# A change to a kernel

A Trainium2 kernel in Tile. Each change is traced through the code before it is run; then its result is given, and at the end why.

## The inputs

From the reference program:

~~~python
D_MODEL = 1024
BATCH = 1
SEQ = 256
DEPTH = 1
CHUNK = 64
HG_HEADS = 8
HG_DK = 64
HG_DV = 64
HG_WIDTH = HG_HEADS * HG_DK
CONV_WIDTH = 512
CONV_K = 3
N_BRANCH = 2
PEER_HEADS = 8
PEER_NKEYS = 128
PEER_N = PEER_NKEYS * PEER_NKEYS
PEER_QDIM = 256
PEER_HALF = PEER_QDIM // 2
PEER_TOPK = 16
PEER_BLOCK = 128
EPS = 1e-6
IN_SPLITS = [HG_WIDTH] * 4 + [CONV_WIDTH] * 3 + [N_BRANCH * D_MODEL]
IN_COLS = sum(IN_SPLITS)
DEPTH_2 = 2
HEAD_DIM = 64
SB_HEADS = 8
SB_WIDTH = SB_HEADS * HEAD_DIM
POOL_WINDOWS = (2, 4, 8, 16)
POOL_WIDTH = D_MODEL // 2
POOL_GROUP = POOL_WIDTH // len(POOL_WINDOWS)
EVEN_IN = 3 * SB_WIDTH + POOL_WIDTH
EVEN_MIX = SB_WIDTH + POOL_WIDTH
MOBA_HEADS = D_MODEL // HEAD_DIM
MOBA_WIDTH = MOBA_HEADS * HEAD_DIM
MOBA_BLOCK = 256
MOBA_TOPK = 3
MOBA_QCHUNK = 16
Q_BLOCK = 128
D_FF = 2816
N_EVEN = (DEPTH_2 + 1) // 2
N_ODD = DEPTH_2 // 2
RMS_EPS = 1e-6
_drawn_inputs = setup_inputs
def setup_inputs(seed=0):
    out = dict(first_inputs(seed))
    for name, value in second_inputs(seed + 1).items():
        if name != "x":
            out[name + "_2"] = value
    return out
def setup_inputs(seed=0):
    import zlib
    import numpy as np
    out = dict(_drawn_inputs(seed))
    spreads = {}
    factors = {'hg_lb_logits': 3.942, 'hg_out_norm_g': 3.575, 'norm_ffn_g': 2.842}
    for name, (base, spread) in spreads.items():
        noise = np.random.default_rng([zlib.crc32(name.encode()), seed]).standard_normal(out[name].shape)
        drawn = base * np.exp(spread * noise) if base else spread * noise
        out[name] = __import__('jax').numpy.asarray(drawn.astype(out[name].dtype))
    for name, factor in factors.items():
        out[name] = (out[name] * factor).astype(out[name].dtype)
    return out
~~~

## The kernel

This version passes the check below. Parts that the changes do not touch are left out, as marked.

~~~python
from contextlib import ExitStack
import numpy as np
import concourse.bacc as bacc
import concourse.bass as bass
import concourse.tile as tile
from concourse import mybir
from concourse.bass_utils import run_bass_kernel_spmd
F32 = mybir.dt.float32
F32R = mybir.dt.float32r
I32 = mybir.dt.int32
U32 = mybir.dt.uint32
U8 = mybir.dt.uint8
AF = mybir.ActivationFunctionType
# ... lines 14 to 20 stand in the diff
KD = D // P
EPS = 1e-6
CB = 8
LEVELS = (4, 8, 16, 32)
BASE = 4
# ... lines 26 to 33 stand in the diff
GAINS = ("norm_mix_g", "norm_ffn_g", "norm_ffn1_2_0", "norm_mix_2_0", "norm_ffn2_2_0",
         "norm_ffn1_2_1", "norm_mix_2_1", "norm_ffn2_2_1", "norm_final_2", "norm_final_g")
VCOLS = {n: i * KD for i, n in enumerate(GAINS)}
_c = len(GAINS) * KD
for _n, _w in (("lb", 8), ("hg_g", 4), ("conv", 12), ("pscale", 4)):
# ... lines 39 to 41 left out
class Net:
    def __init__(self, tc, A, out):
        self.tc, self.nc, self.A, self.out = tc, tc.nc, A, out
        self.order = []
        self.raws, self.his, self.los = {}, {}, {}
        self.c = -1
# ... lines 48 to 56 stand in the diff
            return
        self.raws[i] = self.rawp.tile([P, CB * P], F32, name="raw")
        self.nc.sync.dma_start(self.raws[i], self.A["w"][i])
    def split_hi(self, i):
        if i in self.his or i >= NCHUNK:
            return
        self.load_chunk(i)
        self.his[i] = self.hip.tile([P, CB * P], F32R, name="whi")
        self.nc.scalar.copy(self.his[i], self.raws[i])
    def split_lo(self, i):
# ... lines 67 to 73 stand in the diff
            self.pre(c)
        for i in range(c, c + self.NHI):
            self.split_hi(i)
            self.split_lo(i - 1 if c else i)
        for i in range(c + self.NHI, c + self.NLO + self.NRAW):
# ... lines 79 to 86 stand in the diff
            while s[2] > 0:
                cost = next(s[0], "end")
                if cost == "end":
                    self.sides.remove(s)
                    break
# ... lines 92 to 97 left out
    def hook(self, c, fn):
        self.hooks.append((c, fn))
    def side(self, g, n=1):
        self.sides.append([g, n, 0])
    def drain_sides(self):
        for s in self.sides:
            for _ in s[0]:
                pass
        self.sides = []
# ... lines 107 to 120 left out
        mm(out, wh, xh, start=start, stop=False, skip_group_check=True)
        mm(out, wh, xl, start=False, stop=False, skip_group_check=True)
        mm(out, wl, xh, start=False, stop=stop, skip_group_check=True)
    def pair(self, specs, xh=None, xl=None, nk=KD, pool=None):
        xh = self.xh if xh is None else xh
        xl = self.xl if xl is None else xl
        ps = (pool or self.acc).tile([P, 2, T], F32, name="acc" if pool is None else "sm")
# ... lines 128 to 132 left out
    def tokmajor(self, name, m):
        mm = self.nc.tensor.matmul
        pss = [self.acc.tile([P, 512], F32, name="acc") for _ in range(2)]
        for k in range(KD):
            wh, wl = self.blk(name, k, m, 4)
            for t in range(2):
                xh = self.xh[:, k, t * P:(t + 1) * P]
# ... lines 140 to 144 left out
    def units(self, us):
        for mm, ev in us:
# ... lines 147 to 149 left out
            self.waiting.append(lambda ps=ps, ev=ev: ev(ps))
            if self.norm_pending and self.c - self.first_c < 4:
                continue
            if self.norm_pending:
# ... lines 154 to 156 left out
                def step():
# ... lines 158 to 167 left out
        self.waiting = []
# ... lines 169 to 177 left out
    def stat_k(self, k):
# ... lines 179 to 186 left out
        elif k == 0:
            self.ssum = self.sqp.tile([P, T], F32, name="ssum", bufs=1)
            nc.scalar.activation(self.ssum, xk, AF.Square)
        else:
            sq = self.sqp.tile([P, T], F32, name="sq")
            nc.scalar.activation(sq, xk, AF.Square)
            nc.gpsimd.tensor_tensor(self.ssum, self.ssum, sq, op=ALU.add)
    def rsqrt_a(self, v, w, scale, mul=None):
# ... lines 195 to 197 left out
        nc.vector.tensor_scalar(a, v, scale, EPS if mul is None else 0.0, op0=ALU.mult, op1=ALU.add)
# ... lines 199 to 213 left out
        ps = self.sm.tile([P, 512], F32, name="sm")
# ... lines 215 to 239 left out
    def norm_bcast(self):
        nc = self.nc
        ps = self.sm.tile([P, 2, T], F32, name="sm")
# ... lines 243 to 248 left out
        if self.Rc1 is not None:
            r1 = self.sqp.tile([P, T], F32, name="r1", bufs=1)
            nc.vector.tensor_copy(r1, ps[:, 1, :])
            def rescale():
                for k in range(KD):
                    nc.vector.scalar_tensor_tensor(self.x[:, k, :], self.x[:, k, :], self.gmid[:, k:k + 1],
                                                   r1, op0=ALU.mult, op1=ALU.mult)
# ... lines 256 to 258 left out
        self.nc.vector.tensor_tensor(out, ps, self.R2, op=ALU.mult)
    def split(self, hi, lo, src):
        self.nc.scalar.copy(hi, src)
        self.nc.vector.tensor_tensor(lo, src, hi, op=ALU.subtract)
# ... lines 263 to 283 left out
    def finish_last(self, i, alpha):
        nc = self.nc
        V, S = nc.vector, nc.scalar
# ... lines 287 to 297 left out
        self.last = [self.sqp.tile([P, T], F32, name=n, bufs=1) for n in ("r1", "R")]
# ... lines 299 to 304 left out
    def final(self):
        nc = self.nc
        V, S, G, mm = nc.vector, nc.scalar, nc.gpsimd, nc.tensor.matmul
        ps = self.sm.tile([P, 512], F32, name="sm")
# ... lines 309 to 314 left out
        ps = self.sm.tile([P, 2, T], F32, name="sm")
        self.bcast(ps[:, 0, :], r)
        R = self.sqp.tile([P, T], F32, name="R", bufs=1)
        V.tensor_copy(R, ps[:, 0, :])
        for i in range(4):
            s = slice(2 * i, 2 * i + 2)
            if i < 3:
                V.tensor_tensor(self.x[:, s, :], self.x[:, s, :],
                                R[:, None, :].to_broadcast([P, 2, T]), op=ALU.mult)
            else:
                for k in (6, 7):
                    G.tensor_tensor(self.x[:, k, :], self.x[:, k, :], R, op=ALU.mult)
            o = self.out[2 * i * P:(2 * i + 2) * P, :].rearrange("(k p) t -> p k t", p=P)
            (nc.sync if i < 3 else nc.scalar).dma_start(o, self.x[:, s, :])
    def out_tail(self, name, ks, sl, first, alpha, gcol):
        for i in range(KD // 2):
            for j, k in enumerate(ks):
                for m in (2 * i, 2 * i + 1):
                    self.acc_mm(name, k, m, sl(k), first and j == 0, j == len(ks) - 1)
            self.finish(i, alpha, gcol)
    def run(self, first=0, last=99):
        nc, tc = self.nc, self.tc
        pool = tc.tile_pool
        with pool(name="base", bufs=1) as base, pool(name="sqp", bufs=2) as self.sqp, \
                pool(name="small", bufs=2) as self.small, \
# ... lines 340 to 346 stand in the diff
            self.x = base.tile([P, KD, T], F32, name="x")
            self.xh = base.tile([P, KD, T], F32R, name="xh")
            self.xl = base.tile([P, KD, T], F32R, name="xl")
            self.vec = base.tile([P, NV], F32, name="vec")
# ... lines 351 to 357 stand in the diff
            for i in range(self.NRAW):
                if i > 2:
                    self.load_chunk(i)
                    continue
                self.raws[i] = self.rawp.tile([P, CB * P], F32, name="raw")
                for j in range(2):
                    if i < 2:
                        k = slice(4 * i + 2 * j, 4 * i + 2 * j + 2)
# ... lines 366 to 372 stand in the diff
            nc.vector.memset(self.hsel, 0.0)
            nc.vector.memset(self.hsel[0:64, 0:1], 1.0)
            nc.vector.memset(self.hsel[64:128, 1:2], 1.0)
            for i in range(self.NHI):
                if i > 2:
                    self.split_hi(i)
                    continue
                self.his[i] = self.hip.tile([P, CB * P], F32R, name="whi")
                self.los[i] = self.lop.tile([P, CB * P], F32R, name="wlo")
                for j in range(2):
                    if i < 2:
                        for k in (4 * i + 2 * j, 4 * i + 2 * j + 1):
                            self.norm_k(k, self.gain(GAINS[first]))
                    h = slice(j * hw, j * hw + hw)
                    nc.scalar.copy(self.his[i][:, h], self.raws[i][:, h])
                    nc.vector.tensor_tensor(self.los[i][:, h], self.raws[i][:, h], self.his[i][:, h],
                                            op=ALU.subtract)
            self.norm_pending, self.first_c = True, 1
            for c in range(4):
                for k in (2 * c, 2 * c + 1):
                    self.hook(c, lambda k=k: self.stat_k(k))
            lb = self.lower_bound(base)
            self.hook(4, lambda: next(lb, None))
            self.hook(5, lambda: next(lb, None))
            self.gmid = self.gain("norm_final_g")
            self.gnext = base.tile([P, KD], F32, name="gnext")
            nc.gpsimd.tensor_tensor(self.gnext, self.gmid, self.gain("norm_ffn1_2_0"), op=ALU.mult)
            stages = [
                lambda g: self.mixer1(g), lambda g: self.peer(g),
                lambda g: self.ffn("a0", g), lambda g: self.even(g), lambda g: self.ffn("b0", g),
                lambda g: self.ffn("a1", g), lambda g: self.odd(g), lambda g: self.ffn("b1", g)]
            for i, st in enumerate(stages):
                if i > last:
                    break
                if i < first:
# ... lines 408 to 410 left out
            if last < 90:
                for _ in self.norm_steps():
                    pass
                self.drain_sides()
                for k in range(KD):
                    nc.sync.dma_start(self.out[k * P:(k + 1) * P, :], self.x[:, k, :])
                return
# ... lines 418 to 429 stand in the diff
                self.tc.tile_pool(name="ffa" + tag, bufs=8) as ap:
            ah = {}
            def ev(f, ps):
                gu = wp.tile([P, 2, T], F32, name="gu")
                self.mulR(gu, ps)
# ... lines 435 to 437 left out
                def high():
                    nc.vector.tensor_tensor(s, s, gu[:, 1, :], op=ALU.mult)
                    nc.scalar.copy(hi, s)
                def low():
                    nc.vector.tensor_tensor(lo, s, hi, op=ALU.subtract)
# ... lines 443 to 446 left out
                else:
                    self.hook(self.c + 1, high)
                    self.hook(self.c + 2, low)
            def down(k):
                for m in range(KD):
                    self.acc_mm("down" + tag, k, m, ah[k], k == 0, False)
            tail = 4
            nxt = 0
            for f in range(FF):
# ... lines 456 to 458 left out
                while nxt < min(f - 2, FF - tail - 1) and nxt in ah:
# ... lines 460 to 463 left out
            while nxt < FF - tail:
                down(nxt)
                nxt += 1
            self.out_tail("down" + tag, range(FF - tail, FF), lambda k: ah[k], False, 0.5, gcol)
    def mixer1(self, gcol):
        nc = self.nc
        V, S = nc.vector, nc.scalar
        with self.tc.tile_pool(name="m1", bufs=1) as p1, self.tc.tile_pool(name="m1t", bufs=2) as tp:
            ctx = ExitStack()
            ph = ctx.enter_context(self.tc.tile_pool(name="m1h", bufs=1))
            inner = ExitStack()
            pe = inner.enter_context(self.tc.tile_pool(name="m1e", bufs=2))
            big = lambda n, d=F32, f=4, p=p1: p.tile([P, f, T], d, name=n)
            pr, su, kk, qq = (big(n, p=ph) for n in ("pr", "su", "kk", "qq"))
            v = p1.tile([P, 2, 512], F32, name="v")
            gates = big("gates", F32, 16)
            hg, cbt = big("hg"), big("cb")
            u = p1.tile([P, 4, T + 2], F32, name="u")
# ... lines 482 to 490 stand in the diff
            def ev_f(i, ps):
                s = slice(2 * i, 2 * i + 2)
                self.mulR(pr[:, s, :], ps)
                nc.scalar.activation(pr[:, s, :], pr[:, s, :], AF.Sigmoid)
                yield
                for c in (2 * i, 2 * i + 1):
                    V.tensor_scalar(pr[:, c, :], pr[:, c, :], self.lbt[:, 1, c:c + 1],
                                    self.lbt[:, 0, c:c + 1], op0=ALU.mult, op1=ALU.add)
                yield
                V.tensor_scalar(kk[:, s, :], pr[:, s, :], -1.0, 1.0, op0=ALU.mult, op1=ALU.add)
# ... lines 501 to 506 left out
            def ev_v(ps):
                for t in range(2):
                    nc.scalar.activation(v[:, t, :], ps[t], AF.Copy, scale=self.Rc[:, t:t + 1])
# ... lines 510 to 555 left out
            self.drain_sides()
# ... lines 557 to 576 left out
        nc, V = self.nc, self.nc.vector
# ... lines 578 to 590 left out
    def hgrn(self, ph, qp, E, pr, su, kk, qq, v, masks, oT, hg, late, outs):
        nc = self.nc
        V, S, G, mm = nc.vector, nc.scalar, nc.gpsimd, nc.tensor.matmul
        cols = 4 * T
        flat = lambda t: t.rearrange("p a t -> p (a t)")
# ... lines 596 to 598 left out
        maskf = E[:, 0].rearrange("p a t -> p (a t)")[:, 0:(len(LEVELS) + 1) * P]
# ... lines 600 to 640 left out
        def two_banks(shape):
            return [self.sm.tile(shape, F32, name="sm") for _ in range(2)]
# ... lines 643 to 673 left out
        for li, c in enumerate(levels):
# ... lines 675 to 681 left out
            elif c == 64:
                for t in range(2):
                    ps = two_banks([P, 4, 64])
                    for h in range(8):
                        r = rows_of(qk, h)[:, t * P:(t + 1) * P]
                        mm(ps[h % 2][0:64, h // 2, :], r[:, 0:64], r[:, 64:128], start=True, stop=True,
                           skip_group_check=True)
# ... lines 689 to 692 left out
            else:
                ps = two_banks([P, 4, P])
                for h in range(8):
                    r = rows_of(qk, h)
                    mm(ps[h % 2][:, h // 2, :], r[:, 0:P], r[:, P:T], start=True, stop=True,
                       skip_group_check=True)
# ... lines 699 to 703 left out
            ps = self.sm.tile([P, 512], F32, name="sm")
# ... lines 705 to 713 left out
        ps = self.sm.tile([P, 512], F32, name="sm")
        for t in range(2):
            for i in range(4):
                c = t * 8 + 2 * i
                mm(ps[:, c:c + 2], ssq[:, i, t * P:(t + 1) * P], self.hsel, start=True, stop=True,
                   skip_group_check=True)
# ... lines 720 to 724 left out
        S.copy(rx, r[:, :, None].to_broadcast([P, 16, 64]))
# ... lines 726 to 730 left out
        for h in range(2):
            ps = self.sm.tile([P, 2, T], F32, name="sm")
            for j in range(2):
                for t in range(2):
                    c = t * 8 + 2 * (2 * h + j)
                    mm(ps[:, j, t * P:(t + 1) * P], rx[:, c:c + 2, :].rearrange("p a b -> p (a b)"),
                       self.ident, start=True, stop=True, skip_group_check=True)
            s = slice(2 * h, 2 * h + 2)
            V.tensor_tensor(oT[:, s, :], oT[:, s, :], ps, op=ALU.mult)
            S.copy(yah[:, s, :], oT[:, s, :])
            yield 1.3
            V.tensor_tensor(yal[:, s, :], oT[:, s, :], yah[:, s, :], op=ALU.subtract)
# ... lines 743 to 773 stand in the diff
                def score():
                    p2 = self.sm.tile([P, 2, 2, NKEYS], F32, name="sm")
                    for t in range(2):
# ... lines 777 to 793 stand in the diff
                for k in range(KD):
# ... lines 795 to 826 stand in the diff
                    S.copy(ws[j][0], acts[:, j, :])
            def lo(j):
                if j < NKEYS:
                    V.tensor_tensor(ws[j][1], acts[:, j, :], ws[j][0], op=ALU.subtract)
            def pre(c):
                if c - c0 + 1 not in ws:
# ... lines 833 to 854 stand in the diff
            def tail(i, js):
                for j in js:
                    for m in (2 * i, 2 * i + 1):
                        self.acc_mm("V", j, m, ws[j], j == 0, j == NKEYS - 1)
            n = NKEYS
            for j in range(n - tl):
                for i in range(4):
                    tail(i, [j])
            assert self.ready == n - 1
            self.pre = self.post = None
            self.sqs, gcol = acts[:, 8:24, :].rearrange("p (k c) t -> p k c t", c=2), self.gnext
            tail(0, range(n - 4, n))
            self.finish(0, 1.0, gcol)
            tail(1, range(n - 4, n))
            self.finish(1, 1.0, gcol)
            tail(3, range(n - 4, n - 2))
            tail(2, range(n - 4, n))
# ... lines 872 to 968 stand in the diff
        with self.tc.tile_pool(name="ev", bufs=1) as p1, self.tc.tile_pool(name="evt", bufs=2) as tp:
            big = lambda n, d=F32, f=4: p1.tile([P, f, T], d, name=n)
            v = p1.tile([P, 2, 512], F32, name="v")
            qk = [p1.tile([P, 2, T], F32, name=f"qk{i}") for i in range(4)]
            tri = p1.tile([P, 2, P], F32, name="tri")
            inv = big("inv")
            def consts():
                nc.sync.dma_start(tri, self.A["tri"])
                nc.sync.dma_start(inv, self.A["inv"])
                nc.scalar.preload_act_table_set("natural_log_exp_and_others")
            self.hook(self.c + 4, consts)
            u = p1.tile([P, 4, T + 16], F32, name="u")
            w1, w2 = p1.tile([P, T + 16], F32, name="w1"), p1.tile([P, T + 16], F32, name="w2")
# ... lines 982 to 985 left out
            oh, ol = big("oh", F32R), big("ol", F32R)
# ... lines 987 to 999 left out
            def attn(i):
                zs, ws = [], []
# ... lines 1002 to 1004 left out
                    z = self.sm.tile([P, 512], F32, name="sm")
# ... lines 1006 to 1018 left out
                for j in range(2):
# ... lines 1020 to 1022 left out
                    mm(z[:, T:T + P], tri[:, 0, :], w[:, T:T + P], start=False, stop=True,
                       skip_group_check=True)
# ... lines 1025 to 1028 left out
                o = self.sm.tile([P, 512], F32, name="sm")
# ... lines 1030 to 1040 left out
            def pooling(i):
                for g in (2 * i, 2 * i + 1):
                    src, bufs = u[:, g, :], [w1, w2]
                    for s in range(g + 1):
# ... lines 1045 to 1047 left out
                        src = d
# ... lines 1049 to 1082 left out
            self.drain_sides()
            self.out_tail("ew_out", range(4), sl, False, 1.0, gcol)
    def odd(self, gcol):
        nc = self.nc
        V, S, G, mm = nc.vector, nc.scalar, nc.gpsimd, nc.tensor.matmul
        with self.tc.tile_pool(name="od", bufs=1) as p1, self.tc.tile_pool(name="odt", bufs=2) as tp:
# ... lines 1089 to 1091 left out
            oh, ol = (p1.tile([P, 8, T], F32R, name=n) for n in ("oh", "ol"))
            def consts():
                nc.sync.dma_start(dist, self.A["dist"])
                nc.scalar.preload_act_table_set("natural_log_exp_and_others")
            self.hook(self.c + 4, consts)
            def ev_v(i):
                def f(ps):
                    for t in range(2):
                        S.activation(v[i][:, t, :], ps[t], AF.Copy, scale=self.Rc[:, t:t + 1])
# ... lines 1101 to 1104 left out
            def attn(i):
                ws, sts = [], []
# ... lines 1107 to 1110 left out
                    z = self.sm.tile([P, 512], F32, name="sm")
# ... lines 1112 to 1123 left out
                for w, st in zip(ws, sts):
                    for t, s in sl2:
                        S.activation(w[:, s], w[:, s], AF.Exp, bias=st[:, 2 + t:3 + t], scale=0.125,
                                     accum_out=st[:, 4 + t:5 + t])
# ... lines 1128 to 1135 left out
                    z = self.sm.tile([P, 512], F32, name="sm")
# ... lines 1137 to 1141 left out
                o = self.sm.tile([P, 512], F32, name="sm")
                for j in range(2):
                    h = 2 * i + j
                    w, vv, vs = ws[j], v[h // 8], slice((h % 8) * 64, (h % 8) * 64 + 64)
# ... lines 1146 to 1157 left out
            self.drain_sides()
# ... lines 1159 to 1176 left out
def weights_of(i, order):
    src = sources({n: np.asarray(a) for n, a in i.items()})
    w = np.zeros((NCHUNK, P, CB, P), np.float32)
    for n, (name, k, m) in enumerate(order):
        w[n // CB, :, n % CB, :] = src[name](k, m)
    return w.reshape(NCHUNK, P, CB * P)
def arrays_of(i):
    i = {n: np.asarray(a) for n, a in i.items()}
    A = {"x": np.ascontiguousarray(i["x"][0].T.reshape(KD, P, T).transpose(1, 0, 2))}
    cols = lambda v: np.ascontiguousarray(v.reshape(-1, P).T)
    g = {"norm_mix_g": i["norm_mix_g"][0], "norm_ffn_g": i["norm_ffn_g"][0], "norm_final_g": i["norm_final_g"], "norm_final_2": i["norm_final_2"]}
    for n in ("norm_ffn1_2", "norm_mix_2", "norm_ffn2_2"):
        for l in range(2):
            g[f"{n}_{l}"] = i[n][l]
    vec = np.concatenate([cols(g[n]) for n in GAINS]
                         + [cols(i["hg_lb_logits"][0]), cols(i["hg_lb_logits"][1]), cols(i["hg_out_norm_g"][0])]
                         + [cols(i["conv_w"][0][k]) for k in range(3)]
                         + [cols(i["even_pool_scale_2"][0])], axis=1)
    A["vec"] = np.ascontiguousarray(vec)
    keys = np.stack([i["peer_keys1"][0], i["peer_keys2"][0]], axis=1)
    A["keys"] = np.ascontiguousarray(keys.transpose(3, 0, 1, 2))
    p, c = np.arange(P)[:, None], np.arange(P)[None, :]
# ... lines 1199 to 1206 stand in the diff
    t = np.concatenate([np.broadcast_to(p, (P, P)), np.broadcast_to(p + P, (P, T))], axis=1)
    s = np.concatenate([np.broadcast_to(c, (P, P)), np.broadcast_to(np.arange(T), (P, T))], axis=1)
    A["dist"] = np.where(s <= t, t - s, 1e30).astype(np.float32)
# ... lines 1210 to 1222 stand in the diff
    arrays["w"] = weights_of(inputs, net.order)
    r = run_bass_kernel_spmd(nc, [{"in_" + n: a for n, a in arrays.items()}], core_ids=[0])
    return np.ascontiguousarray(r.results[0]["out_0_dram"].T)[None]
~~~

## The check

Each version is built for the chip and then run in the instruction-level simulator with its race detector on. The run must end, and the outputs must be finite and agree with the reference within bounds. A version can fail by a data race, a semaphore race, a deadlock, NaN or inf, wrong values, a read of memory that it has not written, or a refusal by the build. The simulator fills memory that was never written with NaN and refuses most reads of bytes that still belong to an earlier tile. Tile gives a tile its slot at its first write; tiles of one tag take their slots in the order in which the code first writes them, while other ready work may be reordered; a deadlock over slots is found when the kernel is built. The race detector takes semaphore waits and drains, with what follows from them, as order. Queue order serves between TensorE's matmuls and transposes, except in the row-tile case below; on another engine it does not order a compute instruction's write after an earlier compute instruction's read, whatever the distance. It also counts as data races, when nothing orders them, two engines on one PSUM bank and 32-partition quadrant, reads included; two matmuls from different row tiles of one tiling mode into one bank and quadrant; and two Pool instructions in which different Q7 cores both read or both write the same 16 partitions, the cores being counted from each operand's start partition. A wait on an engine's compute instruction covers its earlier compute instructions. Most reads of SBUF or PSUM bytes last written under another tensor's name are refused, padding included.

## Change 1, to the kernel above

~~~diff
--- before.py
+++ after.py
@@ -14,7 +14,6 @@
 ALU = mybir.AluOpType
 AX = mybir.AxisListType
 PSUM = bass.MemoryType.PSUM
-DRAM = bass.MemoryType.DRAM
 P = 128
 D = 1024
 T = 256
@@ -26,8 +25,8 @@
 NKEYS = 128
 PH = 8
 TOPK = 16
-NZ = 32
-TK = 1.2
+GROUP = 4
+STAGES = 3
 FF = 22
 NBLOCKS = 5220
 NCHUNK = -(-NBLOCKS // CB)
@@ -48,9 +47,9 @@
         self.hooks = []
         self.sides = []
         self.norm_pending, self.norm_wait, self.waiting, self.first_c = False, False, [], None
-        self.nz = 0
         self.sqs = None
         self.pre = self.post = None
+        self.share = False
     NRAW, NHI, NLO = 5, 4, 3
     def load_chunk(self, i):
         if i in self.raws or i >= NCHUNK:
@@ -67,7 +66,8 @@
         if i in self.los or i >= NCHUNK:
             return
         self.los[i] = self.lop.tile([P, CB * P], F32R, name="wlo")
-        self.nc.vector.tensor_tensor(self.los[i], self.raws[i], self.his[i], op=ALU.subtract)
+        e = self.nc.gpsimd if self.share and i % 2 else self.nc.vector
+        e.tensor_tensor(self.los[i], self.raws[i], self.his[i], op=ALU.subtract)
     def boundary(self, c):
         self.c = c
         if self.pre:
@@ -79,8 +79,6 @@
             self.load_chunk(i)
         if self.post:
             self.post(c)
-        if self.nz < NZ and c >= 4:
-            self.zero_fill()
         self.run_hooks(c)
         for s in list(self.sides):
             s[2] += s[1]
@@ -340,7 +338,6 @@
                 pool(name="rawp", bufs=self.NRAW) as self.rawp, \
                 pool(name="hip", bufs=self.NHI) as self.hip, \
                 pool(name="lop", bufs=self.NLO) as self.lop, \
-                pool(name="dram", bufs=1, space=DRAM) as dram, \
                 pool(name="accp", bufs=4, space=PSUM) as self.acc, \
                 pool(name="smp", bufs=4, space=PSUM) as self.sm:
             A = self.A
@@ -351,7 +348,6 @@
             self.ident = base.tile([P, P], F32, name="ident")
             self.ones = base.tile([P, 1], F32, name="ones")
             self.mhalf = base.tile([P, 16], F32, name="mhalf")
-            self.G = dram.tile([NKEYS * NKEYS * T, 1], F32, name="G")
             nc.scalar.dma_start(self.vec, A["vec"])
             nc.scalar.preload_act_table_set("natural_log_exp_and_others")
             hw = CB * P // 2
@@ -366,7 +362,7 @@
                         nc.sync.dma_start(self.x[:, k, :], A["x"][:, k, :])
                     h = slice(j * hw, j * hw + hw)
                     nc.sync.dma_start(self.raws[i][:, h], A["w"][i][:, h])
-            nc.gpsimd.dma_start(self.ident, A["ident"])
+            nc.scalar.dma_start(self.ident, A["ident"])
             nc.vector.memset(self.ones, 1.0)
             nc.vector.memset(self.mhalf, -0.5)
             self.hsel = base.tile([P, 2], F32, name="hsel")
@@ -418,12 +414,6 @@
             self.final()
     def gain(self, name):
         return self.vec[:, VCOLS[name]:VCOLS[name] + KD]
-    def zero_fill(self):
-        n = NKEYS * NKEYS * T // NZ
-        g = self.G.rearrange("(a p r c) o -> a p r (c o)", a=NZ, p=P, c=256)
-        r = n // (P * 256)
-        self.nc.sync.dma_start(g[self.nz], self.zero[:, None, :].to_broadcast([P, r, 256]))
-        self.nz += 1
     def ffn(self, tag, gcol):
         nc = self.nc
         with self.tc.tile_pool(name="ffn" + tag, bufs=3) as wp, \
@@ -482,9 +472,7 @@
             masks = p1.tile([P, len(LEVELS) + 1, P], U8, name="masks")
             E = pe.tile([P, len(LEVELS) + 4, 4, T], F32, name="E", bufs=1)
             maskf = E[:, 0].rearrange("p a t -> p (a t)")[:, 0:(len(LEVELS) + 1) * P]
-            nc.gpsimd.dma_start(maskf.rearrange("p (l s) -> p l s", s=P), self.A["masks"])
-            self.zero = p1.tile([P, 256], F32, name="zero")
-            nc.gpsimd.memset(self.zero, 0.0)
+            nc.sync.dma_start(maskf.rearrange("p (l s) -> p l s", s=P), self.A["masks"])
             nc.gpsimd.memset(u[:, :, 0:2], 0.0)
             def vt(n):
                 return tp.tile([P, 2, T], F32, name=n)
@@ -743,31 +731,34 @@
     def peer(self, gcol):
         nc = self.nc
         V, S, mm = nc.vector, nc.scalar, nc.tensor.matmul
-        with self.tc.tile_pool(name="pe", bufs=1) as p1:
-            acts = p1.tile([P, NKEYS, T], F32, name="acts")
-            tail = acts.rearrange("p j t -> p (j t)")
-            self.top = NKEYS * T
-            def carve(n, dt=F32):
-                self.top -= n
-                a = tail[:, self.top:self.top + n]
-                return a if dt == F32 else a.bitcast(dt)
-            sc = carve(PH * 4 * NKEYS).rearrange("p (h t s n) -> p h t s n", h=PH, t=2, s=2)
-            topk = self.topk(carve, sc)
-            next(topk)
-            live = self.top // T
-            keys = carve(PH * 2 * NKEYS).rearrange("p (h s n) -> p h s n", h=PH, s=2)
+        with self.tc.tile_pool(name="pe", bufs=1) as p1, self.tc.tile_pool(name="peh", bufs=2) as hp:
+            acts = self.acts = p1.tile([P, NKEYS, T], F32, name="acts")
+            self.iota = p1.tile([P, NKEYS], F32, name="iota")
+            self.hot, self.p1 = hp, p1
+            flat = acts.rearrange("p j t -> p (j t)")
+            top = [NKEYS]
+            def rows(n):
+                top[0] -= n
+                return top[0]
+            r = {n: rows(k) for n, k in (("sc", 16), ("val", 2), ("idx", 2), ("idf", 2), ("ab", 2), ("sel", 2),
+                                         ("ts", 1), ("pos", 1), ("gate", 1), ("s2", 1), ("bit", 4), ("cand", 8),
+                                         ("cand2", 1))}
+            live = top[0]
+            kr, qr, xr = rows(8), rows(6), rows(8)
+            keys = flat[:, kr * T:(kr + 8) * T].rearrange("p (h s n) -> p h s n", h=PH, s=2)
             self.hook(self.c + 3, lambda: nc.sync.dma_start(keys, self.A["keys"]))
-            qv = [carve(2 * T).rearrange("p (s t) -> p s t", s=2) for _ in range(3)]
-            xn = carve(KD * T).rearrange("p (k t) -> p k t", k=KD)
+            self.hook(self.c + 4, lambda: nc.sync.dma_start(self.iota, self.A["iota"]))
+            qv = [acts[:, qr + 2 * i:qr + 2 * i + 2, :] for i in range(3)]
+            xn = acts[:, xr:xr + 8, :]
             def normed():
                 for k in range(KD):
                     g = VCOLS["norm_ffn_g"] + k
                     V.scalar_tensor_tensor(xn[:, k, :], self.x[:, k, :], self.vec[:, g:g + 1], self.R,
                                            op0=ALU.mult, op1=ALU.mult)
-                    yield 0.33
-            assert self.nz == NZ
-            while self.nz < NZ:
-                self.zero_fill()
+                    yield 0.5
+            self.share = True
+            self.scored, self.trs = 0, []
+            self.passed, self.done = 0, 0
             def ev(h, ps):
                 q = qv[h % 3]
                 self.mulR(q, ps)
@@ -777,17 +768,28 @@
                         for s in range(2):
                             mm(p2[:, t, s, :], q[:, s, t * P:(t + 1) * P], keys[:, h, s, :], start=True,
                                stop=True, skip_group_check=True)
-                    S.copy(sc[:, h], p2)
+                    d = acts[:, r["sc"] + 2 * h:r["sc"] + 2 * h + 2, :]
+                    S.copy(d.rearrange("p s (t n) -> p t s n", t=2), p2)
+                    self.scored = h + 1
                 self.hook(self.c + 2, score)
                 if h == 0:
-                    self.side(normed(), 0.6)
-                    self.hook(self.c + 2, lambda: self.side(topk, TK))
+                    self.side(normed(), 0.8)
+                    self.hook(self.c + 2, lambda: self.side(self.select(r), 2.0))
             us = self.pairs([(("wq", 2 * h), ("wq", 2 * h + 1)) for h in range(PH)], ev)
             self.units(us[:-1])
             ps = us[-1][0]()
             for k in range(KD):
                 self.split(self.xh[:, k, :], self.xl[:, k, :], xn[:, k, :])
             us[-1][1](ps)
+            def gelu(j, ps):
+                d, n = acts[:, j - 1:j + 1, :], GROUP * self.passed
+                if n < T:
+                    S.activation(d[:, :, n:], ps[:, :, n:], AF.Gelu)
+                if n:
+                    t = hp.tile([P, 2, T], F32, name="ge", bufs=1)
+                    S.activation(t[:, :, :n], ps[:, :, :n], AF.Gelu)
+                    V.tensor_tensor(d[:, :, :n], d[:, :, :n], t[:, :, :n], op=ALU.mult)
+                self.done = j + 1
             for j in range(NKEYS):
                 if j % 2 == 0:
                     ps = self.acc.tile([P, 2, T], F32, name="acc")
@@ -795,32 +797,13 @@
                     self.mm3(ps[:, j % 2, :], "U", k, j, self.xh[:, k, :], self.xl[:, k, :],
                              k == 0 and j % 2 == 0, k == KD - 1)
                 if j == live:
-                    self.drain_sides()
-                if j % 2 == 1:
-                    def gelu(j=j, ps=ps):
-                        S.activation(acts[:, j - 1:j + 1, :], ps, AF.Gelu)
-                    if j < NKEYS - 1:
-                        gelu()
-            gv = self.G.rearrange("(j p t) o -> p j (t o)", p=P, t=T)
-            gt, ws, tl = {}, {}, 4
-            def gload(q):
-                if q >= NKEYS // 4:
-                    return
-                src = gv[:, 4 * q:4 * q + 4, :]
-                if q == 0:
-                    bufs = [self.sqp.tile([P, T], F32, name=n, bufs=b)
-                            for n, b in (("sq", 2), ("sq", 2), ("ssum", 1), ("r1", 1))]
-                    for i in range(4):
-                        nc.gpsimd.dma_start(bufs[i], src[:, i, :])
-                        gt[i] = bufs[i]
-                    return
-                buf = self.xh[:, 4:8, :].bitcast(F32) if q == 1 else acts[:, 4 * q - 8:4 * q - 4, :]
-                nc.gpsimd.dma_start(buf, src)
-                for i in range(4):
-                    gt[4 * q + i] = buf[:, i, :]
-            def weigh(j):
-                if j < NKEYS:
-                    V.tensor_tensor(acts[:, j, :], acts[:, j, :], gt[j], op=ALU.mult)
+                    assert self.passed, "the rows of the selection are still in use"
+                if j % 2 == 1 and j < NKEYS - 1:
+                    gelu(j, ps)
+            self.drain_sides()
+            assert self.passed == T // GROUP
+            self.share = False
+            ws, tl = {}, 4
             def hi(j):
                 if j < NKEYS:
                     ws[j] = (self.xh[:, j % 8, :], self.xl[:, j % 8, :])
@@ -833,22 +816,15 @@
                     hi(c - c0 + 1)
             def post(c):
                 j = c - c0
-                if j % 4 == 3:
-                    gload(j // 4 + 2)
                 while self.ready < min(j + 1 + max(0, j - 119), NKEYS - 1):
                     self.ready += 1
                     if self.ready not in ws:
                         hi(self.ready)
                     lo(self.ready)
-                    weigh(self.ready + 1)
             self.ready = 0
-            gload(0)
-            weigh(0)
-            weigh(1)
             hi(0)
             lo(0)
-            gelu()
-            gload(1)
+            gelu(NKEYS - 1, ps)
             c0 = len(self.order) // CB
             self.pre, self.post = pre, post
             self.open_acc()
@@ -872,97 +848,146 @@
             self.finish(2, 1.0, gcol)
             tail(3, range(n - 2, n))
             self.finish(3, 1.0, gcol)
-    def topk(self, carve, sc):
-        nc, tc = self.nc, self.tc
+    def select(self, r):
+        nc = self.nc
         V, S = nc.vector, nc.scalar
-        iot = carve(16)
-        tok = carve(2)
-        def consts():
-            nc.sync.dma_start(iot, self.A["iota"])
-            nc.sync.dma_start(tok, self.A["tok"])
-        self.hook(self.c + 4, consts)
-        adr = carve(PH * 2 * TOPK, I32).rearrange("p (h t k) -> p h t k", h=PH, t=2)
-        gat = carve(PH * 2 * TOPK).rearrange("p (h t k) -> p h t k", h=PH, t=2)
-        NB = 2
-        val = [carve(64).rearrange("p (t s k) -> p t s k", t=2, s=2) for _ in range(NB)]
-        idx = [carve(64, U32).rearrange("p (t s k) -> p t s k", t=2, s=2) for _ in range(NB)]
-        idf = [carve(64).rearrange("p (t s k) -> p t s k", t=2, s=2) for _ in range(NB)]
-        s2 = carve(4 * NKEYS).rearrange("p (t s n) -> p t s n", t=2, s=2)
-        cand = [carve(512).rearrange("p (t n) -> p t n", t=2) for _ in range(NB)]
-        cand2 = carve(512).rearrange("p (t n) -> p t n", t=2)
-        ts = [carve(32).rearrange("p (t k) -> p t k", t=2) for _ in range(NB)]
-        pos = [carve(32, U32).rearrange("p (t k) -> p t k", t=2) for _ in range(NB)]
-        ab = carve(64, U32).rearrange("p (t s k) -> p t s k", t=2, s=2)
-        abf = carve(64).rearrange("p (t s k) -> p t s k", t=2, s=2)
-        oh = carve(1024).rearrange("p (x k n) -> p x k n", x=4, k=TOPK)
-        sel = carve(64).rearrange("p (t s k) -> p t s k", t=2, s=2)
-        sm_ = carve(8)
-        af = carve(32).rearrange("p (t k) -> p t k", t=2)
-        yield 0
-        for h in range(PH):
-            b = h % NB
-            for t in range(2):
+        acts, iota = self.acts, self.iota
+        H16 = PH * TOPK
+        for t in range(2):
+            half = slice(t * P, t * P + P)
+            def row(n, i=0, dt=F32):
+                a = acts[:, r[n] + i, half]
+                return a if dt == F32 else a.bitcast(dt)
+            def heads(a):
+                return a.rearrange("p (h k) -> p h k", h=PH)
+            s2, c2 = row("s2"), row("cand2")
+            val, idx = [row("val", s) for s in range(2)], [row("idx", s, U32) for s in range(2)]
+            ts, pos = row("ts"), row("pos", 0, U32)
+            for h in range(PH):
+                while h >= self.scored:
+                    yield 100.0
                 for s in range(2):
-                    src, tmp = sc[:, h, t, s, :], s2[:, t, s, :]
-                    vv, ii = val[b][:, t, s, :], idx[b][:, t, s, :]
+                    src = row("sc", 2 * h + s)
+                    vv, ii = val[s][:, h * 16:h * 16 + 16], idx[s][:, h * 16:h * 16 + 16]
                     V.max(vv[:, 0:8], src)
                     V.max_index(ii[:, 0:8], vv[:, 0:8], src)
-                    yield 0.42
-                    V.match_replace(out=tmp, in_to_replace=vv[:, 0:8], in_values=src, imm_value=-3e38)
-                    V.max(vv[:, 8:16], tmp)
-                    V.max_index(ii[:, 8:16], vv[:, 8:16], tmp)
-                    yield 0.63
-            V.tensor_copy(idf[b], idx[b])
-            for t in range(2):
-                c3 = cand[b][:, t, :].rearrange("p (a c) -> p a c", a=TOPK)
-                V.tensor_tensor(c3, val[b][:, t, 0, :, None].to_broadcast([P, TOPK, TOPK]),
-                                val[b][:, t, 1, None, :].to_broadcast([P, TOPK, TOPK]), op=ALU.add)
-                vv, ii = ts[b][:, t, :], pos[b][:, t, :]
-                V.max(vv[:, 0:8], cand[b][:, t, :])
+                    yield 0.68
+                    V.match_replace(out=s2, in_to_replace=vv[:, 0:8], in_values=src, imm_value=-3e38)
+                    V.max(vv[:, 8:16], s2)
+                    V.max_index(ii[:, 8:16], vv[:, 8:16], s2)
+                    yield 1.02
+            a4, b4 = heads(val[0]), heads(val[1])
+            cr = acts[:, r["cand"]:r["cand"] + PH, half]
+            for k in range(5):
+                na, nb = (1 << k, 16 >> k) if k < 4 else (1, 1)
+                a0 = (1 << k) - 1
+                V.tensor_tensor(cr[:, :, 16 * k:16 * k + na * nb].rearrange("p h (a b) -> p h a b", a=na),
+                                a4[:, :, a0:a0 + na, None].to_broadcast([P, PH, na, nb]),
+                                b4[:, :, None, 0:nb].to_broadcast([P, PH, na, nb]), op=ALU.add)
+                if k % 2:
+                    yield 0.6
+            for h in range(PH):
+                c = cr[:, h, 0:65]
+                vv, ii = ts[:, h * 16:h * 16 + 16], pos[:, h * 16:h * 16 + 16]
+                V.max(vv[:, 0:8], c)
+                V.max_index(ii[:, 0:8], vv[:, 0:8], c)
+                V.match_replace(out=c2[:, 0:65], in_to_replace=vv[:, 0:8], in_values=c, imm_value=-3e38)
+                yield 0.83
+                V.max(vv[:, 8:16], c2[:, 0:65])
+                V.max_index(ii[:, 8:16], vv[:, 8:16], c2[:, 0:65])
+                yield 0.53
+            bk, bq, br, bs = (row("bit", i, U32) for i in range(4))
+            f = [row("bit", i) for i in range(4)]
+            ab = [row("ab", s) for s in range(2)]
+            V.tensor_scalar(bk, pos, 4, None, op0=ALU.logical_shift_right)
+            V.tensor_scalar(bq, pos, 15, None, op0=ALU.bitwise_and)
+            V.tensor_scalar(br, bk, -1.0, 4.0, op0=ALU.mult, op1=ALU.add)
+            V.tensor_tensor(bs, bq, br, op=ALU.logical_shift_right)
+            yield 0.9
+            V.tensor_copy(ab[0], bs)
+            V.tensor_tensor(bs, bs, br, op=ALU.logical_shift_left)
+            V.tensor_tensor(ab[1], bq, bs, op=ALU.subtract)
+            yield 0.8
+            V.memset(bs, 1)
+            V.tensor_tensor(br, bs, bk, op=ALU.logical_shift_left)
+            V.tensor_copy(f[1], br)
+            V.scalar_tensor_tensor(ab[0], f[1], -1.0, ab[0], op0=ALU.add, op1=ALU.add)
+            yield 0.9
+            idf = [row("idf", s) for s in range(2)]
+            for s in range(2):
+                V.tensor_copy(idf[s], idx[s])
+            gate, g3 = row("gate"), heads(row("gate"))
+            V.tensor_tensor(g3, heads(ts), heads(ts)[:, :, 0:1].to_broadcast([P, PH, TOPK]), op=ALU.subtract)
+            S.activation(gate, gate, AF.Exp)
+            yield 0.8
+            sel = [row("sel", s) for s in range(2)]
+            oh = acts[:, r["sc"]:r["sc"] + 16, half].rearrange("p r (k a) -> p r k a", a=TOPK)
+            for s in range(2):
+                V.tensor_tensor(oh, ab[s].rearrange("p (r k) -> p r k", k=8)[:, :, :, None]
+                                .to_broadcast([P, 16, 8, TOPK]),
+                                iota[:, None, None, 0:TOPK].to_broadcast([P, 16, 8, TOPK]), op=ALU.is_equal)
+                yield 2.3
+                for i in range(2):
+                    o = oh[:, i::2]
+                    V.tensor_tensor(o, o, heads(idf[s])[:, :, None, :].to_broadcast([P, PH, 8, TOPK]),
+                                    op=ALU.mult)
+                    yield 1.2
+                V.reduce_sum(sel[s].rearrange("p (r k) -> p r k", k=8), oh, axis=AX.X)
+                yield 2.3
+            z = row("s2")
+            V.reduce_sum(z[:, 0:PH], g3, axis=AX.X)
+            V.reciprocal(z[:, PH:2 * PH], z[:, 0:PH])
+            V.tensor_tensor(g3, g3, z[:, PH:2 * PH, None].to_broadcast([P, PH, TOPK]), op=ALU.mult)
+            ps = self.sm.tile([P, 4, P], F32, name="sm")
+            for i, a in enumerate((gate, sel[0], sel[1])):
+                nc.tensor.transpose(ps[:, i, :], a, self.ident)
+            tr = self.hot.tile([P, 3, P], F32, name="tr")
+            S.copy(tr, ps[:, 0:3, :])
+            yield 0.7
+            self.trs.append(tr)
+            if t == 0:
+                self.side(self.gating(), 0.5)
+            for x in self.sides:
+                x[1] = {"select": 1.0, "gating": 0.5 if t == 0 else 0.75}.get(x[0].__name__, x[1])
+    def gating(self):
+        nc = self.nc
+        V, S = nc.vector, nc.scalar
+        acts, G = self.acts, GROUP
+        n = T // G
+        first, second, prod = {}, {}, {}
+        def gates(g):
+            return self.trs[g * G // P][:, :, g * G % P:g * G % P + G]
+        def hots(g):
+            a, b = (self.hot.tile([P, G, NKEYS], F32, name=x) for x in ("ha", "hb"))
+            for o, i in ((b, 1), (a, 2)):
+                V.tensor_tensor(o, gates(g)[:, i, :, None].to_broadcast([P, G, NKEYS]),
+                                self.iota[:, None, :].to_broadcast([P, G, NKEYS]), op=ALU.is_equal)
+            first[g], second[g] = b, a
+        def scale(g):
+            for q in range(G):
+                S.activation(first[g][:, q, :], first[g][:, q, :], AF.Copy, scale=gates(g)[:, 0, q:q + 1])
+        def product(g):
+            prod[g] = ps = self.sm.tile([P, G, NKEYS], F32, name="sm")
+            a, b = second.pop(g), first.pop(g)
+            for q in range(G):
+                nc.tensor.matmul(ps[:, q, :], a[:, q, :], b[:, q, :], start=True, stop=True,
+                                 skip_group_check=True)
+        def use(g):
+            ps, J = prod.pop(g), self.done
+            s = slice(g * G, g * G + G)
+            o = ps.rearrange("p q j -> p j q")
+            if J:
+                V.tensor_tensor(acts[:, 0:J, s], acts[:, 0:J, s], o[:, 0:J, :], op=ALU.mult)
+            if J < NKEYS:
+                S.copy(acts[:, J:, s], o[:, J:, :])
+            self.passed += 1
+        for step in range(n + STAGES):
+            while step < n and step * G // P == len(self.trs):
                 yield 1.0
-                V.max_index(ii[:, 0:8], vv[:, 0:8], cand[b][:, t, :])
-                V.match_replace(out=cand2[:, t, :], in_to_replace=vv[:, 0:8], in_values=cand[b][:, t, :],
-                                imm_value=-3e38)
-                yield 0.67
-                V.max(vv[:, 8:16], cand2[:, t, :])
-                V.max_index(ii[:, 8:16], vv[:, 8:16], cand2[:, t, :])
-                yield 0.7
-            V.tensor_scalar(ab[:, :, 0, :], pos[b], 4, None, op0=ALU.logical_shift_right)
-            V.tensor_scalar(ab[:, :, 1, :], pos[b], 15, None, op0=ALU.bitwise_and)
-            V.tensor_copy(abf, ab)
-            ohx = oh
-            V.tensor_tensor(ohx, abf.rearrange("p t s k -> p (t s) k")[:, :, :, None]
-                            .to_broadcast([P, 4, TOPK, TOPK]),
-                            iot[:, None, None, :].to_broadcast([P, 4, TOPK, TOPK]), op=ALU.is_equal)
-            yield 1.5
-            V.tensor_tensor(ohx, ohx, idf[b].rearrange("p t s k -> p (t s) k")[:, :, None, :]
-                            .to_broadcast([P, 4, TOPK, TOPK]), op=ALU.mult)
-            yield 1.13
-            V.reduce_sum(sel.rearrange("p t s k -> p (t s) k"), ohx, axis=AX.X)
-            yield 1.13
-            V.tensor_scalar(af, sel[:, :, 0, :], float(NKEYS), None, op0=ALU.mult)
-            V.tensor_tensor(af, af, sel[:, :, 1, :], op=ALU.add)
-            for t in range(2):
-                V.tensor_scalar(adr[:, h, t, :], af[:, t, :], float(T), tok[:, t:t + 1], op0=ALU.mult,
-                                op1=ALU.add)
-                V.tensor_scalar(sm_[:, t:t + 1], ts[b][:, t, 0:1], -1.0, None, op0=ALU.mult)
-                S.activation(gat[:, h, t, :], ts[b][:, t, :], AF.Exp, bias=sm_[:, t:t + 1],
-                             accum_out=sm_[:, 2 + t:3 + t])
+            for d, f in ((3, use), (2, product), (1, scale), (0, hots)):
+                if 0 <= step - d < n:
+                    f(step - d)
             yield 1.0
-            V.reciprocal(sm_[:, 4:6], sm_[:, 2:4])
-            for t in range(2):
-                V.tensor_scalar(gat[:, h, t, :], gat[:, h, t, :], sm_[:, 4 + t:5 + t], None, op0=ALU.mult)
-            cur = []
-            for t in range(2):
-                for k in range(TOPK):
-                    d = nc.gpsimd.indirect_dma_start(
-                        out=self.G, out_offset=bass.IndirectOffsetOnAxis(ap=adr[:, h, t, k:k + 1], axis=0),
-                        in_=gat[:, h, t, k:k + 1], in_offset=None, compute_op=ALU.add)
-                    for e in cur:
-                        tc.declare_no_dep(d.ins, e.ins, reason="distinct experts of one head, or tokens")
-                    cur.append(d)
-                    if k % 8 == 7:
-                        yield 0.15
     def even(self, gcol):
         nc = self.nc
         V, S, G, mm = nc.vector, nc.scalar, nc.gpsimd, nc.tensor.matmul
@@ -1199,8 +1224,7 @@
     A["ident"] = np.eye(P, dtype=np.float32)
     A["masks"] = np.stack([((p // (2 * l) == c // (2 * l)) & (p % (2 * l) < l) & (c % (2 * l) >= l))
                            for l in LEVELS] + [(p // BASE == c // BASE) & (p <= c)], axis=1).astype(np.float32)
-    A["iota"] = np.broadcast_to(np.arange(16, dtype=np.float32), (P, 16)).copy()
-    A["tok"] = (np.arange(P)[:, None] + np.array([[0, P]])).astype(np.float32)
+    A["iota"] = np.broadcast_to(np.arange(NKEYS, dtype=np.float32), (P, NKEYS)).copy()
     A["tri"] = np.ascontiguousarray(np.stack([-(p >= c).astype(np.float32), -np.ones((P, P), np.float32)], axis=1))
     cnt = np.stack([1.0 / np.minimum(np.arange(T) + 1, w) for w in (2, 4, 8, 16)]).astype(np.float32)
     A["inv"] = np.ascontiguousarray(np.broadcast_to(cnt, (P, 4, T)))
@@ -1210,13 +1234,13 @@
     return A
 def kernel(**inputs):
     arrays = arrays_of(inputs)
-    nc = bacc.Bacc("TRN2", target_bir_lowering=False, num_devices=1)
+    nc = bacc.Bacc("TRN2", target_bir_lowering=False, num_devices=1, dynamic_dma_scratch_size=1024)
     A = {n: nc.dram_tensor("in_" + n, a.shape, mybir.dt.from_np(a.dtype), kind="ExternalInput").ap()
          for n, a in arrays.items()}
     A["w"] = nc.dram_tensor("in_w", (NCHUNK, P, CB * P), F32, kind="ExternalInput").ap()
     out = nc.dram_tensor("out_0_dram", (D, T), F32, kind="ExternalOutput").ap()
     E = mybir.EngineType
-    with tile.TileContext(nc) as tc, tc.manual_schedule(engines={E.PE, E.DVE, E.Activation, E.SP}):
+    with tile.TileContext(nc) as tc, tc.manual_schedule(engines={E.PE, E.DVE, E.Activation, E.SP, E.Pool}):
         net = Net(tc, A, out)
         net.run()
     assert len(net.order) == NBLOCKS
~~~

### Trace

**Step 1. Hunks in order.**
- Constants: the DRAM pool, `NZ` and `TK` go; `GROUP = 4`, `STAGES = 3`, `self.share` come.
- `split_lo`: odd chunks go to Pool while `share` holds (tag `wlo`).
- `boundary`: `zero_fill` goes, as does DRAM tile `G`; `ident` moves to the Scalar queue, `masks` to SP; `zero` goes.
- `peer`: scratch becomes rows of `acts`; new `iota`, pool `peh` (`tr`, `ge`, `ha`, `hb`); `gelu` folds gates in; `gload`/`weigh` go.
- `topk` becomes `select` plus `gating` (tag `sm` banks).
- `iota` widens to 128; DMA scratch becomes 1024; Pool joins the manual schedule.

**Step 2. Space.** `acts` stays at 128*256*4 = 131072 bytes. New bytes per partition: `iota` 512, `tr` 2*1536 = 3072, `ge` 2048, `ha` and `hb` 2*2048 each = 8192, in all 13824. The Trainium skill gives a 16 KiB DMA-descriptor carveout; cutting it to 1024 frees 15360. The earlier peer phase fitted with the same `acts`, so growth is below what is freed. PSUM remains 4 + 4 banks; `[P, G, NKEYS]` fp32 is 2048 bytes, one bank.

**Step 3. Row map.** 16+2+2+2+2+2+1+1+1+1+4+8+1 = 43, so `live` = 85. `sc` is 112..127, `cand` 86..93, `cand2` 85, then `kr` = 77, `qr` = 71, `xr` = 63. All fit. Views stay within `acts`, so no other tensor's name is involved.

**Step 4. Candidates.** k=0 gives a=0 with 16 b; k=1 gives a=1,2 with 8; k=2 gives a=3..6 with 4; k=3 gives a=7..14 with 2; k=4 gives a=15 with 1. That is 65 columns, and every pair with (a+1)(b+1) <= 16 is among them. Columns 0..64 are all written before `cr[:, h, 0:65]` is read, and `c2[:, 0:65]` before its maximum.

**Step 5. Decoding.** Position 37: k=2, q=5, shift 2, local a=1, b=5-4=1, a=1+4-1=4. Position 64: k=4, q=0, shift 0, a=15, b=0. `f[1]` overlays `bq`, whose last read, `V.tensor_tensor(ab[1], bq, bs, ...)`, comes first. Shifts have uint32 operands throughout. The arithmetic ones involve small integers, exact in fp32.

**Step 6. One-hot lookup.** `oh` takes 16 rows of 8*16 columns. Row 2h+i holds head h, picks 8i..8i+7; `oh[:, i::2]` has 8 rows and meets `idf` of head h. It overwrites `sc` only in half t, after all heads of that half are read. The other half survives.

**Step 7. Gate matrix orientation.** `tr` is [head-pick, 3, token]. `second` is the one-hot of `sel[1]`, `first` that of `sel[0]`; the matmul gives [second key, first key]. Expert = first*128 + second, and `acts` is [second, first, token]: consistent with the old address. The softmax subtracts each head's maximum and divides by the sum in `z`.

**Step 8. Does `gating` overwrite live scratch?** `use` writes `acts[:, J:, s]` down to row 127. For g=0..31 the columns are 0..127; `select` at t=1 uses only columns 128..255. Keys, `qv` and `xn` span both halves, but t=0 needs `scored` = 8, and score 7 is traced after the splits of `xn`. For g=32 the generator waits on `step * G // P == len(self.trs)`, 1 == 1, until the second transpose is out. Closed.

**Step 9. Does each element get gate times gelu exactly once?** At g with J = done, rows below J are multiplied and rows above hold the bare gate. A later `gelu` writes columns n: plainly and multiplies columns :n. After the drain, passed = 64, n = 256, J = 126: rows 126 and 127 hold gates, and the last `gelu` multiplies them. Row 0 is complete before `hi(0)`.

**Step 10. Does `gelu` reach row 85 before `select` ends?** The assertion only asks for `self.passed` nonzero, so the pace must do it. One half costs 8*2*1.70 + 1.2 + 8*1.36 + 3.4 + 14 + 0.7 = 57.4. At 2.0 a boundary t=0 takes about 29; t=1 at 1.0 about 57. A head of wq is 2 chunks and each U row one. With evacuations starting near the sixth chunk, `select` starts near 7, t=0 ends near 36 (j about 20), t=1 near 93 (j about 77), short of 85. The margin is some 8 rows.

**Step 11. Does `yield 100.0` spoil that?** A plain subtraction would stall 50 boundaries and let `gelu` overwrite row 85 and up. The subtracting line is left out. Head h is wanted at boundary about 1.7h; score h is traced about 2h-4 after the first, once held units are evacuated together (`self.c - self.first_c < 4`). For h=7 that is 10 against 11. The wait then seems not to be met, but the burst's spacing is in omitted lines. This stays open as the main risk.

**Step 12. Slots.** At step s the order is use(s-3), product(s-2), scale(s-1), hots(s). Before hots(2), product(0) has read `ha`/`hb` of 0, so two slots suffice. `prod` never exceeds one or two banks. `tr` has two slots for two tiles. `ge` has one, its next write waiting for Vector's read. No cycle appears in written order.

**Step 13. PSUM conflicts.** In `use`, Vector reads `o[:, 0:J]` and Scalar `o[:, J:]` of one bank. The Trainium skill counts two readers on a bank and quadrant as a collision, but the scheduler orders same-bank pairs within a tensor. The four products have disjoint columns and no later accumulation, so clearing bits is harmless.

**Step 14. Pool and moved DMAs.** Pool's subtraction has SBUF operands only, all from partition 0, so cores keep their own partitions. Its float32r output is not ruled out by the Trainium skill. `E` is free when SP loads the masks. Indirect DMAs and their undeclared dependencies go together with `G`, so no read of `G` loses its wait.

**Step 15. Drain.** `select` precedes `gating` in `self.sides`, and a side appended while iterating is still visited, so the wait loop ends.

**Step 16. Weighing.** No certain fault was found. The riskiest access is `gelu` on rows from 84 while t=1 scratch lives; the rates 2.0 and 1.0 close it by about 8 rows, unless the 100.0 wait is met. A pass is forecast, with wrong values the likeliest alternative.

Verdict before the run: it passes the check (chance of passing: 75 in 100).

### Result

The version passed the check. It also gave the right result on a Trainium2 chip.

## Why change 1 passed

A near version deadlocked:

~~~text
DeadlockException: Deadlock detected!
Tile hb_6497 (needed by I-6498, InstTensorTensor from kernel.py::960) is waiting for a slot of tag 'hb' (without tag= or offset=, a tile's tag is its name) of pool 'peh' (bufs=2); all of that tag's slots are held by hb_6402, hb_6447.
Tile raw_6593 (needed by I-6594, InstDMACopy from kernel.py::58) is waiting for a slot of tag 'raw' (without tag= or offset=, a tile's tag is its name) of pool 'rawp' (bufs=5); all of that tag's slots are held by raw_6340, raw_6388, raw_6433, raw_6483, raw_6543.
If the tiles on a line above must be live at the same time, raise bufs= for their tag or give some of them another tag.
[cut]
~~~

From that version to this one (the hunks that bear on the fault; one other is left out):

~~~diff
--- before.py
+++ after.py
@@ -758,5 +758,5 @@
                     yield 0.5
             self.share = True
-            self.scored = 0
+            self.scored, self.trs = 0, []
             self.passed, self.done = 0, 0
             def ev(h, ps):
@@ -945,24 +945,26 @@
             S.copy(tr, ps[:, 0:3, :])
             yield 0.7
-            self.side(self.gating(t, tr), 0.5 if t == 0 else 0.75)
+            self.trs.append(tr)
+            if t == 0:
+                self.side(self.gating(), 0.5)
             for x in self.sides:
-                if x[0].__name__ == "select":
-                    x[1] = 1.0
-    def gating(self, t, tr):
+                x[1] = {"select": 1.0, "gating": 0.5 if t == 0 else 0.75}.get(x[0].__name__, x[1])
+    def gating(self):
         nc = self.nc
         V, S = nc.vector, nc.scalar
         acts, G = self.acts, GROUP
-        n = P // G
+        n = T // G
         first, second, prod = {}, {}, {}
+        def gates(g):
+            return self.trs[g * G // P][:, :, g * G % P:g * G % P + G]
         def hots(g):
             a, b = (self.hot.tile([P, G, NKEYS], F32, name=x) for x in ("ha", "hb"))
             for o, i in ((b, 1), (a, 2)):
-                V.tensor_tensor(o, tr[:, i, g * G:g * G + G, None].to_broadcast([P, G, NKEYS]),
+                V.tensor_tensor(o, gates(g)[:, i, :, None].to_broadcast([P, G, NKEYS]),
                                 self.iota[:, None, :].to_broadcast([P, G, NKEYS]), op=ALU.is_equal)
             first[g], second[g] = b, a
         def scale(g):
             for q in range(G):
-                i = g * G + q
-                S.activation(first[g][:, q, :], first[g][:, q, :], AF.Copy, scale=tr[:, 0, i:i + 1])
+                S.activation(first[g][:, q, :], first[g][:, q, :], AF.Copy, scale=gates(g)[:, 0, q:q + 1])
         def product(g):
             prod[g] = ps = self.sm.tile([P, G, NKEYS], F32, name="sm")
@@ -981,4 +983,6 @@
             self.passed += 1
         for step in range(n + STAGES):
+            while step < n and step * G // P == len(self.trs):
+                yield 1.0
             for d, f in ((3, use), (2, product), (1, scale), (0, hots)):
                 if 0 <= step - d < n:
@@ -1237,5 +1241,5 @@
     out = nc.dram_tensor("out_0_dram", (D, T), F32, kind="ExternalOutput").ap()
     E = mybir.EngineType
-    with tile.TileContext(nc) as tc, tc.manual_schedule(engines={E.PE, E.DVE, E.Activation, E.SP}):
+    with tile.TileContext(nc) as tc, tc.manual_schedule(engines={E.PE, E.DVE, E.Activation, E.SP, E.Pool}):
         net = Net(tc, A, out)
         net.run()
~~~

The place most easily broken is the two-slot tags `ha`/`hb` in pool `peh`. One `gating` pipeline keeps two generations live: `hots(g)` and `hots(g-1)`, the latter released by `product` in the next step, before the next `hots`. That fills `bufs=2` exactly.

The near version started a second generator with `self.side(self.gating(t, tr), ...)` whenever a half of `select` ended. The first needed 35 steps, about 70 boundaries at 0.5, while the second half of `select` needs about 57 at 1.0. So they overlapped, and one pipeline alone already fills both slots. One generator's `hots` then needs a third slot ahead of the `product` that would free one. The message shows such a wait: `hb_6497` waits, held by `hb_6402` and `hb_6447`. Likely one of the two holders belongs to each generator. The blocked Vector instruction then also holds back the splits that free `raw` slots, likely the second line, `raw_6593`.

This version creates one generator, under `if t == 0:`, and `while step < n and step * G // P == len(self.trs)` makes it wait for the second transpose. The rule comes from the code's `bufs=2` and the message. `E.Pool` joining the manual schedule also differs; its share was not run alone.

The trace in hindsight. The forecast was right. Step 12 decided it: `product(0)` before `hots(2)` lets two slots suffice, and `prod` in fact holds at most one bank. It did not name the single generator as what makes that count hold, and step 16 put the main risk elsewhere.

Step 11's "10 against 11" rounds down: 1.7 times 7 is 11.9. The conclusion keeps its direction. Step 8's "For g=32 the generator waits" is a guard rather than an expected stall: by step 10's pace about 28 steps are done when the second transpose arrives.

Steps 10 and 11 rested on left-out lines. The pass settles that the pace suffices here and that nothing harmful follows from `yield 100.0`; the margin of 8 rows stays an estimate.

To carry over. When a software pipeline run as a side generator fills its tag's slots exactly, check whether a second instance can start before the first ends. Count live tiles over all instances in issue order, since the release may be traced after the blocked write.
